# A change to a kernel

A Trainium2 kernel in raw Bass. Each change is traced through the code before it is run; then its result is given, and at the end why.

## The inputs

From the reference program:

~~~python
D_MODEL = 1024
BATCH = 1
SEQ = 128
DEPTH = 2
DEC_BATCH = 1
DEC_SEQ = 128
PAST_LEN = 128
GRID_W = 64
NORM_EPS = 1e-6
MLA_HEADS = 4
MLA_NOPE = 128
MLA_ROPE = 64
MLA_V = 128
Q_LORA = 384
KV_LORA = 256
ROPE_BASE = 10000.0
MLA_SCALE = (MLA_NOPE + MLA_ROPE) ** -0.5
Q_BLOCK = 128
GDN_HEADS = 4
GDN_DK = 64
GDN_DV = 64
GDN_CONV = 3
GDN_CHUNK = 64
RWKV_HEADS = 4
RWKV_N = 64
RWKV_W_LORA = 64
RWKV_A_LORA = 64
RWKV_G_LORA = 128
RWKV_GN_EPS = 64e-5
N_EXPERTS = 64
TOP_K = 8
N_GROUPS = 8
TOPK_GROUPS = 4
D_EXPERT = 256
D_SHARED = 256
ROUTE_SCALE = 2.5
MOE_BLOCK = 128
MLA_W = MLA_HEADS * MLA_V
GDN_QK = GDN_HEADS * GDN_DK
GDN_W = GDN_HEADS * GDN_DV
RWKV_W = RWKV_HEADS * RWKV_N
MIX_W = MLA_W + GDN_W + RWKV_W
GDN_CONV_CH = 2 * GDN_QK + GDN_W
P_MLA = Q_LORA + KV_LORA + MLA_ROPE
P_GDN = GDN_CONV_CH + GDN_W + 4 * GDN_HEADS
P_RWKV = 3 * RWKV_W + 2 * RWKV_W_LORA + 2 * RWKV_A_LORA + RWKV_G_LORA
P_IN = P_MLA + P_GDN + P_RWKV
~~~

The reference program's inputs, by name, type and shape:

~~~text
x_prompt: float32 [1, 128, 1024]
x_sample: float32 [1, 128, 1024]
cache_mla_ckv: float32 [1, 2, 128, 256]
cache_mla_kpe: float32 [1, 2, 128, 64]
state_gdn: float32 [1, 2, 2, 4, 64, 64]
state_rwkv: float32 [1, 2, 2, 4, 64, 64]
c: float32 [1, 1024]
c_ctx: float32 [1024]
ada_w: float32 [2, 1024, 6144]
ada_b: float32 [2, 6144]
norm1: float32 [2, 1024]
w_in: float32 [2, 1024, 2896]
mla_q_norm: float32 [2, 384]
mla_w_uq: float32 [2, 384, 768]
mla_kv_norm: float32 [2, 256]
mla_w_ukv: float32 [2, 256, 1024]
gdn_conv: float32 [2, 3, 768]
gdn_a_log: float32 [2, 2, 4]
gdn_dt_bias: float32 [2, 2, 4]
gdn_norm: float32 [2, 64]
rwkv_mu_prev: float32 [2, 1152]
rwkv_mu_next: float32 [2, 1152]
rwkv_w0: float32 [2, 2, 256]
rwkv_w2: float32 [2, 2, 64, 256]
rwkv_a0: float32 [2, 2, 256]
rwkv_a2: float32 [2, 2, 64, 256]
rwkv_g2: float32 [2, 128, 256]
rwkv_k_k: float32 [2, 256]
rwkv_k_a: float32 [2, 256]
rwkv_r_k: float32 [2, 4, 64]
rwkv_gn_w: float32 [2, 256]
rwkv_gn_b: float32 [2, 256]
w_out: float32 [2, 1024, 1024]
norm2: float32 [2, 1024]
moe_router: float32 [2, 1024, 64]
moe_bias: float32 [2, 64]
moe_w_gu: float32 [2, 64, 1024, 512]
moe_w_down: float32 [2, 64, 256, 1024]
shared_w_gu: float32 [2, 1024, 512]
shared_w_down: float32 [2, 256, 1024]
norm_f: float32 [1024]
~~~

## The kernel

This version passes the check below. Parts that the changes do not touch are left out, as marked.

~~~python
from contextlib import ExitStack
import numpy as np
import concourse.bass as bass
from concourse import mybir
F32 = mybir.dt.float32
I32 = mybir.dt.int32
BF16 = mybir.dt.bfloat16
U32 = mybir.dt.uint32
ALU = mybir.AluOpType
ACT = mybir.ActivationFunctionType
AX = mybir.AxisListType.X
T = 128
D = 1024
KD = D // 128
LAYERS = 2
# ... lines 16 to 19 left out
MLA_SCALE = (NOPE + ROPE) ** -0.5
# ... lines 21 to 31 left out
P_IN = Z_R + 1152
ZC = 6
ZW = [512] * 5 + [P_IN - 2560]
EXPERTS = 64
# ... lines 36 to 41 left out
MORE = TOP_K * 2 * T // CAP
# ... lines 43 to 45 left out
NOWHERE = 2 * T
# ... lines 47 to 57 left out
def constants():
# ... lines 59 to 71 left out
    for k in range(LEVELS):
        L = 1 << k
        m = (p // (2 * L) == f // (2 * L)) & (p // L % 2 == 0) & (f // L % 2 == 1)
        for d, mask in enumerate((m, m.T)):
            c[f"level{k}_{d}"] = np.concatenate([mask[64 * b:64 * b + 64, 64 * b:64 * b + 64] for b in range(2)])
    c["eye"] = p % 64 == np.arange(64)[None, :]
    return np.concatenate([np.asarray(c[n], np.float32).reshape(T, -1) for n in CONSTS], 1)
GATES = [(w, q, n) for w in range(2) for q in range(2) for n in range(2)]
# ... lines 80 to 87 stand in the diff
    for k in range(1, LEVELS):
        t += [(("X", kind, g, k, b), "V") for g, b in both]
        for g in range(2):
            t += [(("Y", kind, g, k, b), "A") for b in range(2)] * (k < LEVELS - 1)
            t += [(("YT", kind, g, k, b), "AV"[b]) for b in range(2)]
    t += [(("U", kind, g, b), "AV"[b]) for g, b in both]
    t += [(("V", kind, g, b), "AV"[b]) for g, b in both]
    t += [(("W", kind, g, b), "V") for g, b in both]
    return t + [(("O", kind, 0), "V"), (("O", kind, 1), "V"), (("S", kind), "V")]
# ... lines 97 to 103 stand in the diff
        t += [(("modT",) + turning, "V")] if turning else []
        turning = None
        for la, j, q in chunk_parts(l, c):
# ... lines 107 to 117 stand in the diff
    t += [(("score", g, h), "A") for g, h in ATTEND[0:2]]
    for i, (g, h) in enumerate(ATTEND):
        t += [(("pT", g, h), "V")] + [(("score",) + q, "A") for q in ATTEND[i + 2:i + 3]]
        t += [(("gate",) + GATES[i], "A"), (("mla", g, h), "V")]
# ... lines 122 to 129 stand in the diff
    for g in range(2):
        t += [(("cc", 1), "A"), (("S0T", 1), "V")] * g
        t += [((s, g, d, hp), "V") for d in range(2) for hp in range(2) for s in ("PB", "PK")]
    t += [(("RS", 1), "A"), (("R", 0), "A"), (("R", 1), "A")]
# ... lines 134 to 140 stand in the diff
    return t
class Tiles:
    def __init__(self):
        self.order, self.index, self.who, self.rank, self.start, self.used = [], [], [], [], [], []
# ... lines 145 to 161 left out
    def filled(self, l, name):
        return self.start[l] + self.index[l][name] + 1
    def emptied(self, l, name):
        return self.rank[l][name]
def pieces(l):
# ... lines 167 to 176 stand in the diff
    return {"w_in": ("z", piece[1], 1), "w_out": ("out", piece[1], 1), "uq": ("qpe", 1), "ukv": ("v", 2),
            "router": ("route", 1)}[piece if isinstance(piece, str) else piece[0]]
# ... lines 179 to 190 stand in the diff
    y_prompt, y_sample, new_ckv, new_kpe, new_gdn, new_rwkv = outs
    with ExitStack() as ctx:
        def sb(name, n, parts=128):
            return ctx.enter_context(nc.sbuf_tensor(name, [parts, n], F32))
        def sem(name):
            return ctx.enter_context(nc.semaphore(name))
        ring = [sb(f"ring{s}", 4096) for s in range(SLOTS)]
# ... lines 198 to 201 left out
        HT = sb("hT", KD * 2 * T)
# ... lines 203 to 206 left out
        most = ctx.enter_context(nc.sbuf_tensor("more_blocks", [128, 1 + 2 * MORE], I32))
        P = ctx.enter_context(nc.psum_tensor("P", [128, 8, 512], F32))
        def cst(name, parts=128):
# ... lines 210 to 217 left out
        def v3(ap, k):
            return ap.rearrange("p (k n) -> p k n", k=k)
        ident = cst("ident")
        x = v3(X[:, :], 2)
        hT = v3(HT[:, :], KD)
# ... lines 223 to 238 left out
        sm = {}
# ... lines 240 to 246 left out
        modT = sm["modT"].rearrange("p (l m k g) -> p l m k g", l=LAYERS, m=6, k=KD)
# ... lines 248 to 266 left out
        cqT, ckvT = v3(mla["cqT"], 3), v3(mla["ckvT"], 2)
# ... lines 268 to 277 left out
        def work(g, o, n, parts=128):
# ... lines 279 to 285 left out
        KRT = [work(g, 4096, 2048, 64).rearrange("p (d h s t) -> p d h s t", d=2, h=HEADS, s=2) for g in range(2)]
# ... lines 287 to 350 left out
        c_in = sem("c_in")
        zeroed = sem("cT_zeroed")
        ident_in = sem("identity_in")
        ring_in = [sem(f"ring_in{s}") for s in range(SLOTS)]
        down_in = [sem(f"down_in{s}") for s in range(SLOTS)]
        filled = sem("tile_filled")
        empty = {"V": sem("tile_emptied_v"), "A": sem("tile_emptied_a")}
# ... lines 358 to 366 left out
        ss_eps = sem("mean_square_ready")
# ... lines 368 to 373 stand in the diff
        silu_done = sem("z_activated")
# ... lines 375 to 414 left out
        xT = {"A": sem("xT_ready_a"), "V": sem("xT_ready_v")}
# ... lines 416 to 429 left out
        own_step = sem("own_step")
# ... lines 431 to 436 left out
        def _(sp):
# ... lines 438 to 441 left out
            def blocks(ap):
# ... lines 443 to 464 stand in the diff
                        if l == 0 and i == SLOTS - 1:
                            sp.dma_start(C[:, 128:], consts[:, 128:]).then_inc(const_in, 16)
                    elif what[0] == "w_in":
# ... lines 468 to 486 left out
                def load_gu(s, e):
                    sp.dma_start(v3(ring[s][:, :], 2), whole(gu_all[bass.ds(e, 1), :, :])).then_inc(ring_in[s], 16)
                def load_down(s, e):
                    sp.dma_start(down[s], pairs(dn_all[bass.ds(e, 1), :, :])).then_inc(down_in[s], 16)
                def main_pair(p, u, first):
                    for i in range(2):
# ... lines 493 to 499 stand in the diff
                            sp.wait_ge(g_full, base + p - 1)
                        sp.nop().then_inc(own_step, 1)
                        load_gu(s, l * EXPERTS + 2 * p + i)
                    for i in range(2):
# ... lines 504 to 508 left out
                        sp.nop().then_inc(own_step, 1)
# ... lines 510 to 516 left out
                sp.nop().then_inc(own_step, 1)
                more_here = sp.value_load(most[0:1, 0:1], min_val=0, max_val=MORE)
                def more_pair(j, first=False):
# ... lines 520 to 522 left out
                    sp.nop().then_inc(own_step, 1)
                    for s in range(2):
                        load_gu(s, l * EXPERTS + e[s])
                    if first:
                        sp.wait_ge(y_full, base + (PAIRS_MAIN - 1))
                        sp.nop().then_inc(own_step, 1)
                    for s in range(2):
                        load_down(s, l * EXPERTS + e[s])
                def no_more(j, n):
                    sp.wait_ge(y_full, base + j + PAIRS_MAIN)
                    sp.nop().then_inc(own_step, 1)
                    for s in range(2):
                        sp.nop().then_inc(ring_in[s], 16 * n)
# ... lines 536 to 549 left out
                sp.nop().then_inc(own_step, 1)
            sp.wait_ge(x_done, LAYERS + 1)
            sp.dma_start(normf, a["norm_f"].rearrange("(a n) -> a n", a=1).partition_broadcast(128)
                         ).then_inc(normf_in, 16)
            for g, dst in enumerate((y_prompt, y_sample)):
                sp.wait_ge(y_ready, g + 1)
                sp.dma_start(dst[0], xo[:, g, :]).then_inc(y_out, 16)
            sp.wait_ge(y_out, 32)
            sp.wait_ge(ckv_out, 32 * LAYERS)
            sp.wait_ge(state_out, 32 * LAYERS)
        @block.tensor
        def _(pe):
# ... lines 562 to 569 left out
            def need(l, name):
                pe.wait_ge(empty[tiles.who[l][name]], tiles.emptied(l, name))
# ... lines 572 to 578 left out
            order, settled = [0], [False]
            cT = v3(sm["cT"], KD)
# ... lines 581 to 595 stand in the diff
                        for t in range(4):
                            last = pe.matmul(b[32 * t:32 * t + 32, :], cT[:, 2 * q + k, :],
                                             w[:, k, 512 * t:512 * t + 512], start=q == 0 and k == 0,
                                             stop=q == 3 and k == 1, skip_group_check=True)
                    last.then_inc(filled if q == 3 else ada_used, 1)
                    pe.nop().then_inc(narrow_turns, 1)
                def turn_ada(la, j):
                    b = tile(l, ("modT", la, j))
                    need(l, ("ada", la, j))
                    for k in range(4):
                        last = pe.transpose(b[:, 128 * k:128 * k + 128], stage.rearrange("r (p k) -> r k p", k=4)[:, k, :],
                                            ident)
                    last.then_inc(filled, 1)
                def gate(w, q, h):
                    b = tile(l, ("gate", w, q, h))
                    for k in range(4):
                        last = mm(b[:, 128 * k:128 * k + 128],
                                  modT[:, l, 2 + 3 * w, 4 * h + k, q:q + 1].to_broadcast([128, T]), ident, True, True)
                    last.then_inc(filled, 1)
# ... lines 615 to 622 stand in the diff
                    for g in range(2):
                        for n in range(2):
                            b = tile(l, (which, g, n))
                            if n == 0:
                                pe.wait_ge(xn_ready, l * 4 + (xn_count + g))
                            for k in range(4):
                                src = (xs1 if which == "h1" else xs)[:, g, 512 * n:512 * n + 512]
                                last = pe.transpose(b[:, 128 * k:128 * k + 128],
                                                    src.rearrange("r (p k) -> r k p", k=4)[:, k, :], ident)
                            last.then_inc(filled, 1)
                to_columns("h1", 1)
# ... lines 634 to 664 stand in the diff
                    gd = gg[:, d, :, :]
# ... lines 666 to 669 left out
                    b = tile(l, ("cqT", g))
# ... lines 671 to 674 left out
                for blk in range(3):
                    b = tile(l, ("ckvT", blk))
                    pe.wait_ge(ckv_ready, l * 3 + (blk + 1))
# ... lines 678 to 684 stand in the diff
                    for h in (2 * hp, 2 * hp + 1):
                        for k in range(3):
                            last = mm(b[:, 256 * (h % 2):256 * (h % 2) + 256], uq[:, k, 192 * h:192 * h + 128],
                                      cqT[:, k, :], k == 0, k == 2)
                    last.then_inc(filled, 1)
                for g in range(2):
                    b = tile(l, ("qpe", g))
                    for k in range(3):
# ... lines 693 to 706 stand in the diff
                    for k in range(2):
                        last = mm(b[:, 0:384], ukv[:, k, 256 * h:256 * h + 128], ckvT[:, k, :], k == 0, k == 1)
                    last.then_inc(filled, 1)
                for blk in range(3):
                    b = tile(l, ("v", blk))
                    for k in range(2):
# ... lines 713 to 719 stand in the diff
                def score(g, h):
# ... lines 721 to 726 left out
                for n, (g, h) in enumerate(ATTEND):
# ... lines 728 to 735 left out
                    if n == 0:
                        pe.wait_ge(mod_ready, 2 * l + 2)
# ... lines 738 to 744 left out
                def solve(ki):
# ... lines 746 to 757 left out
                    for g in range(2):
                        out = [tile(l, ("T1", kind, g, b)) for b in range(2)]
                        pe.wait_ge(tt_ready, l * 4 + (2 * ki + g + 1))
                        blocks(out, TT[g], eye)
                    for k in range(1, LEVELS):
                        for g in range(2):
                            out = [tile(l, ("X", kind, g, k, b)) for b in range(2)]
                            pe.wait_ge(lm_ready, 2 * LEVELS * (2 * l + ki) + (2 * k + g + 1))
# ... lines 766 to 791 left out
                        out = [tile(l, ("V", kind, g, d)) for d in range(2)]
# ... lines 793 to 836 left out
                for name, s in (("kS", 1), ("qS", 0)):
                    b = tile(l, (name, 1))
                    for d in range(2):
                        for h in range(HEADS):
# ... lines 841 to 846 stand in the diff
                        c0 = Z_WD + 64 * q
# ... lines 848 to 858 left out
                        last.then_inc(filled, 1)
# ... lines 860 to 865 stand in the diff
                    need(l, ("W", "gdn", g, 1))
# ... lines 867 to 870 left out
                b = tile(l, ("S", "gdn"))
# ... lines 872 to 947 left out
                b = tile(l, ("S", "rwkv"))
# ... lines 949 to 956 left out
                for g in range(2):
                    for n in range(2):
# ... lines 959 to 961 left out
                            last = pe.transpose(b[:, 128 * k:128 * k + 128], z[:, g, c0:c0 + 128], ident)
# ... lines 963 to 984 stand in the diff
                        for k in range(4):
                            last = pe.transpose(bk[:, 128 * k:128 * k + 128],
                                                hT[:, 4 * n + k, 128 * g:128 * g + 128], ident)
                        last.then_inc(filled, 1)
# ... lines 989 to 995 stand in the diff
                for g in range(2):
                    for k in range(KD):
                        last = mm(P[:, gub[g], :], hT[:, k, 128 * g:128 * g + 128], w[:, k, :], k == 0, k == KD - 1)
# ... lines 999 to 1036 left out
                def gate_up(i, n, s0, loaded, free=None):
                    for s in range(2):
                        pe.wait_ge(ring_in[s0 + s], loaded[s])
# ... lines 1040 to 1117 left out
                pe.nop().then_inc(own_step, 1)
# ... lines 1119 to 1146 left out
        def _(act):
            def row(ap, l):
                return ap[l:l + 1, :].partition_broadcast(128)
            def f(l, name):
                act.wait_ge(filled, tiles.filled(l, name))
                return P[:, tiles.bank(l, name), :]
            def done(ins, name):
                assert tiles.rank[now[0]][name] == cnt[0] + 1 and tiles.who[now[0]][name] == "A", name
                cnt[0] += 1
# ... lines 1156 to 1163 stand in the diff
            act.dma_start(sm["adabT"].rearrange("p (m k) -> p m k", k=4),
                          a["ada_b"].rearrange("l (m p k) -> p (l m) k", p=128, k=4)).then_inc(adab_in, 16)
# ... lines 1166 to 1173 stand in the diff
                now[0] = l
                act.wait_ge(x_done, l + 1)
                def stage_ada(la, j):
                    name = ("ada", la, j)
                    done(act.activation(stage, f(l, name), ACT.Copy), name)
                def norm(which, n):
# ... lines 1180 to 1184 left out
                    act.wait_ge(ss_eps, n)
# ... lines 1186 to 1194 stand in the diff
                for j, (tap, mu) in enumerate(((0, "rwkv_mu_prev"), (2, "rwkv_mu_next"))):
# ... lines 1196 to 1234 left out
                act.activation(sm["t16"], sm["t16"], ACT.Ln, bias=1.0).then_inc(gates_a, 1)
# ... lines 1236 to 1240 left out
                act.activation(sm["nqk"], sm["nqk"], ACT.Exp, scale=-0.5).then_inc(gates_a, 1)
                act.wait_ge(ckv_ready, l * 3 + 3)
                act.dma_start(new_ckv[0, l:l + 1, :, :].rearrange("a t c -> (a t) c"), ckvn[:, 0, :]
# ... lines 1244 to 1249 stand in the diff
                for blk in range(3):
                    name = ("ckvT", blk)
# ... lines 1252 to 1265 left out
                act.wait_ge(filled, tiles.filled(l, ("v", 2)))
# ... lines 1267 to 1273 left out
                def attend(n):
# ... lines 1275 to 1278 left out
                    ins = act.activation(prob[h % 2][:, 0:128 * nk], f(l, name)[:, 0:128 * nk], ACT.Exp,
                                         bias=sm["mx"][:, h:h + 1], scale=MLA_SCALE, accum_out=sm["sum"][:, h:h + 1])
# ... lines 1281 to 1285 left out
                for n in range(8):
# ... lines 1287 to 1290 left out
                    dst = gateB[:, w, q, 512 * h:512 * h + 512].rearrange("p (q k) -> p k q", k=4)
# ... lines 1292 to 1313 left out
                act.wait_ge(filled, tiles.filled(l, ("mla", 1, 3)))
# ... lines 1315 to 1326 left out
                act.wait_ge(empty["V"], tiles.emptied(l, ("decay",)))
# ... lines 1328 to 1330 left out
                for g in range(2):
# ... lines 1332 to 1337 stand in the diff
                    name = ("gdT", g)
# ... lines 1339 to 1353 left out
                def root(pi):
# ... lines 1355 to 1359 left out
                    act.activation(nq, nq, ACT.Exp, scale=-0.5).then_inc(fin_a, 1)
# ... lines 1361 to 1377 left out
                for g in range(2):
                    for d in range(2):
                        for s in ("KTt", "RT", "BT", "KhT"):
                            name = (s, g, d)
                            b = v3(f(l, name)[0:64, :], HEADS)
                            dst = {"KTt": KRT[g][:, d, :, 0, :], "RT": KRT[g][:, d, :, 1, :], "BT": BT[g][:, d, :, :],
# ... lines 1384 to 1398 left out
                for g in range(2):
                    for n in range(2):
                        name = ("mixT", g, n)
                        done(act.activation(hT[:, 4 * n:4 * n + 4, 128 * g:128 * g + 128], v3(f(l, name), 4), ACT.Copy),
# ... lines 1403 to 1408 stand in the diff
                for g in range(2):
# ... lines 1410 to 1414 left out
                assert cnt[0] == max(r for n, r in tiles.rank[l].items() if tiles.who[l][n] == "A")
                sh_banks = [n for n in range(8) if n != tiles.bank(l, ("pos",))]
                gub, tb = sh_banks[4:6], sh_banks[6]
                for g in range(2):
                    act.wait_ge(sh_full, l * 2 + (g + 1))
                    act.activation(sg[g], P[:, gub[g], 0:FF], ACT.Silu).then_inc(sh_silu, 1)
# ... lines 1421 to 1426 left out
                def x_half(i, n):
                    act.wait_ge(xT_full, n + 1)
                    act.activation(xe[i][:, 0:4, :], v3(P[:, xy[0], :], 4), ACT.Copy).then_inc(xT["A"], 1)
                def silu(i, n):
                    act.wait_ge(g_full, n + 1)
                    act.activation(sg[i], P[:, gb, 0:FF], ACT.Silu).then_inc(silu_e, 1)
                def turned(i, n):
# ... lines 1434 to 1463 left out
                act.nop().then_inc(own_step, 1)
# ... lines 1465 to 1490 left out
            act.wait_ge(x_done, LAYERS + 1)
# ... lines 1492 to 1495 left out
            act.wait_ge(ss_eps, 2 * LAYERS + 1)
            act.activation(sm["rs"][:, 0:2], sm["ss"][:, 2:4], ACT.Ln)
            act.drain()
            act.activation(sm["rs"][:, 2:4], sm["rs"][:, 0:2], ACT.Exp, scale=-0.5).then_inc(rs_ready, 1)
        @block.vector
        def _(dve):
            def f(l, name):
                dve.wait_ge(filled, tiles.filled(l, name))
                return P[:, tiles.bank(l, name), :]
            def done(ins, name):
                assert tiles.rank[now[0]][name] == cnt[0] + 1 and tiles.who[now[0]][name] == "V", name
                cnt[0] += 1
                ins.then_inc(empty["V"], 1)
# ... lines 1509 to 1522 left out
            for l in range(LAYERS):
                now[0] = l
                def normalise(n, which, first=False):
                    norm(n)
                    for g in range(2):
                        dve.tensor_scalar((xs, xs1)[which == 0][:, g, :], x[:, g, :], sm["rs"][:, 2 + g:3 + g], None,
                                          ALU.mult).then_inc(xn_ready, 1)
# ... lines 1530 to 1545 stand in the diff
                    groups = b.rearrange("p (k m h c) -> p m h k c", k=4, m=2, h=2)[:, :, :, :, 0:2]
                    for m in range(2):
                        last = tt(modT[:, la, 2 * j + m, :, :].rearrange("p (h k) g -> p h k g", h=2), groups[:, m, :, :, :],
                                  adabT[:, la, 2 * j + m, :].rearrange("p (h k a) -> p h k a", h=2, a=1
                                                                       ).to_broadcast([128, 2, 4, 2]), ALU.add)
                    done(last, name)
                    if j != 1:
                        dve.drain()
                        scale = modT[:, la, 1 if j == 0 else 4, :, :]
                        dve.tensor_scalar(scale, scale, 1.0, None, ALU.add)
# ... lines 1556 to 1562 stand in the diff
                dve.wait_ge(mix_in, l * 80 + 80)
                c0 = mix3[:, 2, 768:1920]
                tt(c0, mix3[:, 0, 768:1920], mix3[:, 1, 768:1920], ALU.add)
# ... lines 1566 to 1582 stand in the diff
                        done(tt(conv_t[0], bp[:, 0:CONV], mix3[:, 0, m0:m0 + CONV], ALU.mult), ("zp", g, c))
                        done(tt(conv_t[1], bn[:, 0:CONV], mix3[:, 1, m0:m0 + CONV], ALU.mult), ("zn", g, c))
# ... lines 1585 to 1619 left out
                    dve.scalar_tensor_tensor(out=cqn[:, g, :], in0=z[:, g, 0:QL], scalar=sm["rs"][:, 2 * g:2 * g + 1],
                                             in1=small["q_norm"], op0=ALU.mult, op1=ALU.mult).then_inc(cq_ready, 1)
# ... lines 1622 to 1647 left out
                    tt(qk, qk, wide(sm["nqk"][:, 8 * g:8 * g + 8], 64), ALU.mult).then_inc(fin_v, 1)
# ... lines 1649 to 1654 stand in the diff
                    if g == 0:
# ... lines 1656 to 1659 left out
                    else:
                        dve.tensor_copy(rt[:, 1, 0:256], b[:, 0:256])
                        dve.drain()
                        src = rt[:, 1, 0:256].rearrange("p (h a s n) -> p (h a) s n", h=4, a=2, s=2)
                        dst = rt[:, 0, 0:256].rearrange("p (h a s n) -> p (h a) s n", h=4, a=2, s=2)
# ... lines 1665 to 1698 left out
                def solve(ki):
# ... lines 1700 to 1702 left out
                    for g in range(2):
# ... lines 1704 to 1709 stand in the diff
                                name = ("X", kind, g, k, b)
# ... lines 1711 to 1734 left out
                dve.wait_ge(filled, tiles.filled(l, ("mla", 1, 3)))
# ... lines 1736 to 1800 left out
                for g in range(2):
                    kk = nat[g]["kk"]
# ... lines 1803 to 1850 left out
                for g in range(2):
                    kk = nat[g]["kk"]
# ... lines 1853 to 1873 left out
                for g in range(2):
                    if g:
                        name = ("S0T", g)
                        b = f(l, name)
                        dve.wait_ge(empty["A"], tiles.emptied(l, ("cc", g)))
# ... lines 1879 to 1996 left out
                assert cnt[0] == max(r for n, r in tiles.rank[l].items() if tiles.who[l][n] == "V")
# ... lines 1998 to 2012 left out
                def x_half(i, n):
                    dve.wait_ge(xT_full, n + 1)
                    dve.tensor_copy(xe[i][:, 4:8, :], v3(P[:, xy[1], :], 4)).then_inc(xT["V"], 1)
# ... lines 2016 to 2027 left out
                def main_pair(p, u, final=False):
# ... lines 2029 to 2032 left out
                    if not final:
                        dve.wait_ge(t_full, n + 1)
                        dve.nop().then_inc(own_step, 1)
# ... lines 2036 to 2046 left out
                dve.nop().then_inc(own_step, 1)
                more_here = dve.value_load(most[0:1, 0:1], min_val=0, max_val=MORE)
                def more_pair(j):
                    n = base + j + PAIRS_MAIN
                    dve.wait_ge(t_full, n)
                    dve.nop().then_inc(own_step, 1)
                    for s in range(2):
                        e = dve.value_load(most[0:1, bass.ds(2 * j + (1 + s), 1)], min_val=0, max_val=EXPERTS - 1)
                        at = dve.value_load(most[0:1, bass.ds(2 * j + (1 + MORE + s), 1)], min_val=0, max_val=NOWHERE)
# ... lines 2056 to 2085 left out
                dve.nop().then_inc(own_step, 1)
# ... lines 2087 to 2097 left out
                dve.scalar_tensor_tensor(out=xo[:, g, :], in0=x[:, g, :], scalar=sm["rs"][:, 2 + g:3 + g], in1=normf,
                                         op0=ALU.mult, op1=ALU.mult).then_inc(y_ready, 1)
        @block.gpsimd
        def _(pool):
            pool.memset(sm["cT"], 0.0).then_inc(zeroed, 1)
# ... lines 2103 to 2105 left out
            for l in range(LAYERS):
                pool.wait_ge(mix_c, l + 1)
                for g in range(2):
                    for c, c0 in enumerate(SHIFTED):
                        pool.wait_ge(filled, tiles.filled(l, ("zn", g, c)))
                        zc = z[:, g, c0:c0 + CONV]
                        pool.tensor_tensor(zc, zc, mix3[:, 2, CONV * c:CONV * c + CONV], ALU.mult).then_inc(z_mid, 1)
                for ki, kind in enumerate(KINDS):
                    for k in range(LEVELS):
                        for g in range(2):
                            if k == 0:
                                pool.wait_ge(at_ready, l * 4 + (2 * ki + g + 1))
                            elif k == 2:
                                pool.wait_ge(tt_ready, l * 4 + (2 * ki + g + 1))
                            elif k > 2:
                                pool.wait_ge(filled, tiles.filled(l, ("X", kind, g, k - 2, 1)))
# ... lines 2122 to 2128 left out
                for g in range(2):
                    pool.wait_ge(empty["A"], tiles.emptied(l, ("rows", g, 1)))
# ... lines 2131 to 2139 left out
                pool.nop().then_inc(own_step, 1)
# ... lines 2141 to 2149 left out
                src, dst = row["first"], row["scan"]
                for k in range(6):
# ... lines 2152 to 2155 left out
                    src, dst = dst, src
# ... lines 2157 to 2163 left out
                    pool.tensor_scalar(row["slot"], row["scan"], float(c), None, ALU.add)
                    pool.drain()
                    pool.tensor_tensor(row["slot"], row["slot"], row["hold"], ALU.mult)
# ... lines 2167 to 2170 left out
                        pool.tensor_tensor(hit, many(row["slot"], MORE // 2),
                                           wide(cst("iota", 1)[:, 1 + js.start:1 + js.stop], EXPERTS), ALU.subtract)
# ... lines 2173 to 2175 left out
                        pool.tensor_tensor(hit, hit, many(cst("index", 1), MORE // 2), ALU.mult)
# ... lines 2177 to 2224 left out
~~~

## The check

Each version is built for the chip and then run in the instruction-level simulator with its race detector on. The run must end, and the outputs must be finite and agree with the reference within bounds. A version can fail by a data race, a semaphore race, a deadlock, NaN or inf, wrong values, a read of memory that it has not written, or a refusal by the build. The simulator fills memory that was never written with NaN and refuses most reads of bytes that still belong to an earlier tile. The race detector takes semaphore waits and drains, with what follows from them, as order. Queue order serves between TensorE's matmuls and transposes, except in the row-tile case below; on another engine it does not order a compute instruction's write after an earlier compute instruction's read, whatever the distance. It also counts as data races, when nothing orders them, two engines on one PSUM bank and 32-partition quadrant, reads included; two matmuls from different row tiles of one tiling mode into one bank and quadrant; and two Pool instructions in which different Q7 cores both read or both write the same 16 partitions, the cores being counted from each operand's start partition. A wait on an engine's compute instruction covers its earlier compute instructions. Most reads of SBUF or PSUM bytes last written under another tensor's name are refused, padding included.

## Change 1, to the kernel above

~~~diff
--- before.py
+++ after.py
@@ -80,8 +80,9 @@
 ATTEND = [(g, h) for g in range(2) for h in range(HEADS)]
 KINDS = ["gdn", "rwkv"]
 def chunk_parts(l, c):
-    parts = [(l, j, q) for j in (1, 2) for q in range(4)] + [(l + 1, 0, q) for q in range(4)] * (l + 1 < LAYERS)
-    return parts[2 * c:2 * c + 2]
+    return [(l, 1, c - 1)] if 1 <= c <= 4 else []
+def ahead_parts(l):
+    return [(l + 1, 0, q) for q in range(4)] if l + 1 < LAYERS else []
 def solve_tiles(kind):
     both = [(g, b) for g in range(2) for b in range(2)]
     t = [(("T1", kind, g, b), "A") for g, b in both]
@@ -97,7 +98,7 @@
 def plan(l):
     t = []
     t += [(("ada", 0, 0), "A"), (("modT", 0, 0), "V")] * (l == 0)
-    t += [(("h1", g, n), "V") for g in range(2) for n in range(2)]
+    t += [(("h1", g, n), "VA"[g]) for g in range(2) for n in range(2)]
     turning = None
     for c in range(ZC):
         t += [(("z", c, g), "A") for g in range(2)]
@@ -107,11 +108,9 @@
             if q == 3:
                 t += [(("ada", la, j), "A")]
                 turning = (la, j)
-    t += [((s, 0, c), "V") for c in range(5) for s in ("zp", "zn")]
-    t += [(("modT",) + turning, "V")] if turning else []
-    t += [((s, 1, c), "V") for c in range(5) for s in ("zp", "zn")]
-    t += [(("decay",), "V")]
-    t += [(("cqT", g), "A") for g in range(2)] + [(("ckvT", b), "A") for b in range(3)]
+    t += [((s, g, c), "V") for g in range(2) for c in range(5) for s in ("zp", "zn")]
+    t += [(("ada", l, 2), "A"), (("decay",), "V")]
+    t += [(("cqT", g), "A") for g in range(2)] + [(("ckvT", b), "A") for b in range(3)] + [(("modT", l, 2), "V")]
     t += [(("qT", k), "A") for k in range(2)] + [(("qpe", g), "V") for g in range(2)]
     t += [(("qpeT", g), "A") for g in range(2)]
     t += [(("kT", h), "A") for h in range(HEADS)] + [(("v", b), "V") for b in range(3)]
@@ -122,8 +121,10 @@
     t += [(("qkT", g, s), "A") for g in range(2) for s in range(2)]
     t += [(("row", g, d), "V") for g in range(2) for d in range(2)]
     t += [((s, g), "V") for g in range(2) for s in ("kk", "qk")] + [(("kS", 1), "V"), (("qS", 1), "V")]
+    t += [(("ada", l + 1, 0), "A")] if ahead_parts(l) else []
     t += [((s, g), "A") for g in range(2) for s in ("wdT", "gdT")]
     t += [((s, g), "V") for g in range(2) for s in ("wpre", "apre")] + [(("rgate", g), "A") for g in range(2)]
+    t += [(("modT", l + 1, 0), "V")] if ahead_parts(l) else []
     t += solve_tiles("gdn")
     t += [(("cum", 0), "A"), (("suf", 0), "A"), (("cum", 1), "A")]
     t += [((s, g, d), "A") for g in range(2) for d in range(2) for s in ("KTt", "RT", "BT", "KhT")]
@@ -134,7 +135,7 @@
     t += solve_tiles("rwkv")
     t += [(("mixT", g, n), "A") for g in range(2) for n in range(2)]
     t += [(("out", n, g), "V") for n in range(2) for g in range(2)]
-    t += [(("h2", g, n), "V") for g in range(2) for n in range(2)]
+    t += [(("h2", g, n), "VA"[g]) for g in range(2) for n in range(2)]
     t += [(("route", g), "V") for g in range(2)]
     t += [(("rows", g, n), "A") for g in range(2) for n in range(2)]
     t += [(("pos",), "V")]
@@ -167,10 +168,14 @@
     p = [("ada", 0, 0, q) for q in range(4)] * (l == 0)
     for c in range(ZC):
         p += [("w_in", c)] + [("ada",) + part for part in chunk_parts(l, c)]
-    return p + ["uq", "ukv"] + [("w_out", n) for n in range(2)] + ["router", "shared"]
+    p += ["uq", "ukv"]
+    spare = [("ada", l, 2, q) for q in range(4)] + [("ada",) + part for part in ahead_parts(l)]
+    spare += [("w_out", n) for n in range(2)]
+    return [(w, i % SLOTS) for i, w in enumerate(p)] + [(w, i % 2) for i, w in enumerate(spare)] + \
+        [("router", 2), ("shared", 3)]
+SLOTS = 4
 PIECES = [pieces(l) for l in range(LAYERS)]
-SLOTS = 4
-assert all(len(p) % SLOTS == 0 for p in PIECES) and EXPERTS % SLOTS == 0
+assert all(p[-12 if ahead_parts(l) else -8][1] == 0 for l, p in enumerate(PIECES))
 def last_tile(piece):
     if piece[0] == "ada":
         return piece[0:3]
@@ -179,12 +184,18 @@
 def parts_used(l, piece):
     la, j, q = piece[1:]
     return 3 * (3 * la + j) + q + 1
+def index_of(l, what):
+    return [w for w, _ in PIECES[l]].index(what)
+def held_by(l, i):
+    earlier = [w for w, s in PIECES[l][:i] if s == PIECES[l][i][1]]
+    return earlier[-1] if earlier else None
 def ring_in_at(l, i):
-    return ring_before(l, i % SLOTS) + sum(16 * (1 + (w[0] == "w_in")) for w in PIECES[l][i % SLOTS:i + 1:SLOTS])
+    slot = PIECES[l][i][1]
+    return ring_before(l, slot) + sum(16 * (1 + (w[0] == "w_in")) for w, s in PIECES[l][:i + 1] if s == slot)
 def ring_before(l, s):
     return ring_pieces(l - 1, s) + 16 * (EXPERTS // SLOTS + PAIRS_MORE * (s < 2)) if l else 0
 def ring_pieces(l, s):
-    return ring_in_at(l, len(PIECES[l]) - SLOTS + s)
+    return ring_in_at(l, max(i for i, p in enumerate(PIECES[l]) if p[1] == s))
 DOWN_LAYER = [16 * EXPERTS // SLOTS + 16 * PAIRS_MORE * (s < 2) + 16 * (s == 3) for s in range(SLOTS)]
 def build(nc, a, consts, outs):
     tiles = Tiles()
@@ -368,6 +379,7 @@
         rs_ready = sem("rstd_ready")
         xn_ready = sem("xn_ready")
         mod_ready = sem("modulation_ready")
+        mod_col = sem("first_modulation_ready")
         ada_used = sem("modulation_weights_used")
         z_mid = sem("z_scaled")
         conv_done = sem("conv_done")
@@ -443,22 +455,25 @@
                 return ap.rearrange("a (h p k) n -> p (a h) k n", h=2, p=128)
             def whole(ap):
                 return ap.rearrange("a (h p k) n -> p (a h) (k n)", h=2, p=128)
+            c16 = v3(sm["c16"], 2)
+            for g, src in enumerate((a["c_ctx"].rearrange("(a n) -> a n", a=1), a["c"])):
+                sp.dma_start(c16[:, g, :], src.rearrange("a (p k) -> p (a k)", p=128)).then_inc(c_in, 16)
             for l in range(LAYERS):
                 def piece(i, k, n, src):
-                    if i >= SLOTS:
-                        held = PIECES[l][i - SLOTS]
-                        if held[0] == "ada" and held[3] < 3:
-                            sp.wait_ge(ada_used, parts_used(l, held))
-                        else:
-                            sp.wait_ge(filled, tiles.filled(l, last_tile(held)))
-                    dst = ring[i % SLOTS][:, 0:k * n]
+                    held = held_by(l, i)
+                    slot = PIECES[l][i][1]
+                    if held and held[0] == "ada" and held[3] < 3:
+                        sp.wait_ge(ada_used, parts_used(l, held))
+                    elif held:
+                        sp.wait_ge(filled, tiles.filled(l, last_tile(held)))
+                    dst = ring[slot][:, 0:k * n]
                     if len(src.shape) == 3:
-                        sp.dma_start(v3(dst, k), src).then_inc(ring_in[i % SLOTS], 16)
+                        sp.dma_start(v3(dst, k), src).then_inc(ring_in[slot], 16)
                     else:
                         dst = dst.rearrange("p (h k n) -> p h k n", h=2, k=k // 2)
                         for h in range(2):
-                            sp.dma_start(dst[:, h, :, :], src[:, h, :, :]).then_inc(ring_in[i % SLOTS], 16)
-                for i, what in enumerate(PIECES[l]):
+                            sp.dma_start(dst[:, h, :, :], src[:, h, :, :]).then_inc(ring_in[slot], 16)
+                for i, (what, _) in enumerate(PIECES[l]):
                     if what[0] == "ada":
                         la, j, q = what[1:]
                         piece(i, 2, 2048, pairs(a["ada_w"][la:la + 1, :, 2048 * j:2048 * j + 2048])[:, 2 * q:2 * q + 2, :])
@@ -493,7 +508,7 @@
                         s = 2 * u + i
                         if first:
                             if s < 3:
-                                sp.wait_ge(filled, tiles.filled(l, last_tile(PIECES[l][len(PIECES[l]) - SLOTS + s])))
+                                sp.wait_ge(filled, tiles.filled(l, last_tile([w for w, t in PIECES[l] if t == s][-1])))
                             else:
                                 sp.wait_ge(sh_full, l * 2 + 2)
                         elif i == 0:
@@ -581,15 +596,16 @@
             for l in range(LAYERS):
                 order[0] = 0
                 pe.wait_ge(x_done, l + 1)
-                def piece(i):
-                    pe.wait_ge(ring_in[i % SLOTS], ring_in_at(l, i))
-                    return ring[i % SLOTS]
-                i = 0
-                def ada_part(la, j, q, at):
+                def piece(what):
+                    i = index_of(l, what)
+                    slot = PIECES[l][i][1]
+                    pe.wait_ge(ring_in[slot], ring_in_at(l, i))
+                    return ring[slot]
+                def ada_part(la, j, q):
                     k_tile = tiles.index[l][("ada", la, j)]
                     if q == 0 and k_tile >= 8:
                         need(l, tiles.order[l][k_tile - 8])
-                    w = v3(piece(at)[:, :], 2)
+                    w = v3(piece(("ada", la, j, q))[:, :], 2)
                     b = tile(l, ("ada", la, j)) if q == 3 else P[:, k_tile % 8, :]
                     pe.nop().then_inc(narrow_turns, 1)
                     for k in range(2):
@@ -615,8 +631,7 @@
                 if l == 0:
                     pe.wait_ge(cT_ready, 1)
                     for q in range(4):
-                        ada_part(0, 0, q, i + q)
-                    i += 4
+                        ada_part(0, 0, q)
                     pe.wait_ge(ident_in, 16)
                     turn_ada(0, 0)
                 def to_columns(which, xn_count):
@@ -634,31 +649,29 @@
                 need(l, ("h1", 1, 1))
                 turning = None
                 for c in range(ZC):
-                    w = v3(piece(i)[:, 0:KD * ZW[c]], KD)
+                    w = v3(piece(("w_in", c))[:, 0:KD * ZW[c]], KD)
                     for g in range(2):
                         b = tile(l, ("z", c, g))
                         for k in range(KD):
                             last = mm(b[:, 0:ZW[c]], hT[:, k, 128 * g:128 * g + 128], w[:, k, :], k == 0, k == KD - 1)
                         last.then_inc(filled, 1)
-                    i += 1
                     if turning:
                         turn_ada(*turning)
                     turning = None
                     for la, j, q in chunk_parts(l, c):
-                        ada_part(la, j, q, i)
-                        i += 1
+                        ada_part(la, j, q)
                         if q == 3:
                             turning = (la, j)
                 need(l, ("z", ZC - 1, 1))
                 if l == 0:
                     pe.wait_ge(const_in, 16)
                 for g in range(2):
-                    if g and turning:
-                        turn_ada(*turning)
                     for c, c0 in enumerate(SHIFTED):
                         for s, shift in (("zp", "prev"), ("zn", "next")):
                             b = tile(l, (s, g, c))
                             mm(b[:, 0:CONV], cst(shift), z[:, g, c0:c0 + CONV], True, True).then_inc(filled, 1)
+                    for q in (2 * g, 2 * g + 1):
+                        ada_part(l, 2, q)
                 b = tile(l, ("decay",))
                 pe.wait_ge(gates_v, l * 4 + 4)
                 for d in range(2):
@@ -678,7 +691,8 @@
                     for k in range(2):
                         pe.transpose(b[:, 128 * k:128 * k + 128], ckvn[:, blk, 128 * k:128 * k + 128], ident)
                     turn_narrow(b[0:64, 256:384], kpe[:, blk, :], ident).then_inc(filled, 1)
-                uq = v3(piece(i)[:, 0:3 * 768], 3)
+                turn_ada(l, 2)
+                uq = v3(piece("uq")[:, 0:3 * 768], 3)
                 need(l, ("cqT", 1))
                 for hp in range(2):
                     b = tile(l, ("qT", hp))
@@ -693,14 +707,13 @@
                         w = uq[:, k, :].rearrange("p (h n) -> p h n", h=HEADS)[:, :, NOPE:NOPE + ROPE]
                         last = mm(b[:, 0:256], cqT[:, k, 128 * g:128 * g + 128], w, k == 0, k == 2)
                     last.then_inc(filled, 1)
-                i += 1
                 for g in range(2):
                     b = tile(l, ("qpeT", g))
                     pe.wait_ge(qpe_ready, l * 2 + (g + 1))
                     for h in range(HEADS):
                         last = turn_narrow(b[0:64, 128 * h:128 * h + 128], qpe[:, g, 64 * h:64 * h + 64], ident)
                     last.then_inc(filled, 1)
-                ukv = v3(piece(i)[:, 0:2048], 2)
+                ukv = v3(piece("ukv")[:, 0:2048], 2)
                 need(l, ("ckvT", 2))
                 for h in range(HEADS):
                     b = tile(l, ("kT", h))
@@ -713,7 +726,6 @@
                         w = ukv[:, k, :].rearrange("p (h n) -> p h n", h=HEADS)[:, :, NOPE:NOPE + VDIM]
                         last = mm(b, ckvT[:, k, 128 * blk:128 * blk + 128], w, k == 0, k == 1)
                     last.then_inc(filled, 1)
-                i += 1
                 need(l, ("qpeT", 1))
                 need(l, ("v", 2))
                 need(l, ("kT", 3))
@@ -841,6 +853,8 @@
                             c0 = 64 * (4 * d + h)
                             last = mm(b[:, c0:c0 + 64], qkT[1][:, s, h, :], S0g[:, d, h, :], True, True)
                     last.then_inc(filled, 1)
+                for la, j, q in ahead_parts(l):
+                    ada_part(la, j, q)
                 for g in range(2):
                     b = tile(l, ("wdT", g))
                     for q in range(4):
@@ -860,6 +874,8 @@
                 for g in range(2):
                     b = tile(l, ("rgate", g))
                     mm(b[:, 0:256], gdT[g], g2, True, True).then_inc(filled, 1)
+                if ahead_parts(l):
+                    turn_ada(l + 1, 0)
                 solve(0)
                 for g in range(2):
                     b = tile(l, ("O", "gdn", g))
@@ -963,22 +979,20 @@
                         last.then_inc(filled, 1)
                 need(l, ("mixT", 1, 1))
                 for n in range(2):
-                    w = v3(piece(i)[:, :], KD)
+                    w = v3(piece(("w_out", n))[:, :], KD)
                     for g in range(2):
                         b = tile(l, ("out", n, g))
                         for k in range(KD):
                             last = mm(b, hT[:, k, 128 * g:128 * g + 128], w[:, k, :], k == 0, k == KD - 1)
                         last.then_inc(filled, 1)
-                    i += 1
                 to_columns("h2", 3)
                 need(l, ("h2", 1, 1))
-                w = v3(piece(i)[:, 0:KD * EXPERTS], KD)
+                w = v3(piece("router")[:, 0:KD * EXPERTS], KD)
                 for g in range(2):
                     b = tile(l, ("route", g))
                     for k in range(KD):
                         last = mm(b[:, 0:EXPERTS], hT[:, k, 128 * g:128 * g + 128], w[:, k, :], k == 0, k == KD - 1)
                     last.then_inc(filled, 1)
-                i += 1
                 for g in range(2):
                     for n in range(2):
                         bk = tile(l, ("rows", g, n))
@@ -989,7 +1003,7 @@
                 bk = tile(l, ("pos",))
                 need(l, ("route", 1))
                 need(l, ("rows", 1, 1))
-                w = v3(piece(i)[:, :], KD)
+                w = v3(piece("shared")[:, :], KD)
                 sh_banks = [n for n in range(8) if n != tiles.bank(l, ("pos",))]
                 sums, xy, tb, gb = sh_banks[0:4], sh_banks[4:6], sh_banks[6], tiles.bank(l, ("pos",))
                 gub = xy
@@ -1156,8 +1170,6 @@
                 ins.then_inc(empty["A"], 1)
             cnt, now = [0], [0]
             c16 = v3(sm["c16"], 2)
-            for g, src in enumerate((a["c_ctx"].rearrange("(a n) -> a n", a=1), a["c"])):
-                act.dma_start(c16[:, g, :], src.rearrange("a (p k) -> p (a k)", p=128)).then_inc(c_in, 16)
             act.dma_start(C[:, 0:128], consts[:, 0:128]).then_inc(ident_in, 16)
             for g, src in enumerate((a["x_prompt"], a["x_sample"])):
                 act.dma_start(x[:, g, :], src[0]).then_inc(x_in, 16)
@@ -1166,8 +1178,9 @@
             for w, name in enumerate(("norm1", "norm2")):
                 act.dma_start(nT[:, w, :, :].rearrange("p l (h k) -> p (l h) k", k=4),
                               a[name].rearrange("l (h p k) -> p (l h) k", h=2, k=4)).then_inc(adab_in, 16)
+            act.wait_ge(zeroed, 1)
+            act.activation(sm["rs"][:, 0:1], sm["cT"][:, 4:5], ACT.Silu)
             act.wait_ge(c_in, 32)
-            act.wait_ge(zeroed, 1)
             act.activation(v3(sm["cT"], KD)[:, :, 0:2], c16.rearrange("p g k -> p k g"), ACT.Silu
                            ).then_inc(cT_ready, 1)
             for l in range(LAYERS):
@@ -1186,9 +1199,21 @@
                     act.activation(sm["rs"][:, 0:2], sm["ss"][:, 2:4], ACT.Ln)
                     act.drain()
                     act.activation(sm["rs"][:, 2:4], sm["rs"][:, 0:2], ACT.Exp, scale=-0.5).then_inc(rs_ready, 1)
+                def columns(which):
+                    for h in range(2):
+                        name = (f"h{which + 1}", 1, h)
+                        b = f(l, name)
+                        for k in range(4):
+                            kk = 4 * h + k
+                            last = act.activation(hT[:, kk, 128:256], b[:, 128 * k:128 * k + 128], ACT.Identity,
+                                                  bias=modT[:, l, 3 * which, kk, 1:2],
+                                                  scale=modT[:, l, 3 * which + 1, kk, 1:2])
+                        done(last, name)
                 norm(0, l * 2 + 1)
                 if l == 0:
                     stage_ada(0, 0)
+                act.wait_ge(mod_col, l + 1)
+                columns(0)
                 for name in small:
                     act.dma_start(small[name], row(small_src[name], l)).then_inc(small_in, 16)
                 conv = a["gdn_conv"]
@@ -1244,6 +1269,7 @@
                               ).then_inc(ckv_out, 16)
                 act.dma_start(new_kpe[0, l:l + 1, :, :].rearrange("a t c -> (a t) c"), kpe[:, 0, :]
                               ).then_inc(ckv_out, 16)
+                stage_ada(l, 2)
                 for g in range(2):
                     name = ("cqT", g)
                     done(act.activation(cqT[:, :, 128 * g:128 * g + 128], v3(f(l, name)[:, 0:384], 3), ACT.Copy), name)
@@ -1332,6 +1358,8 @@
                     for d in range(2):
                         act.wait_ge(dec_v, l * 4 + (2 * g + d + 1))
                         act.activation(PB[g][:, d, :, :], PB[g][:, d, :, :], ACT.Exp, scale=-1.0).then_inc(dec_a, 1)
+                if ahead_parts(l):
+                    stage_ada(l + 1, 0)
                 for g in range(2):
                     name = ("wdT", g)
                     done(act.activation(nat[g]["wdT"][0:64, :], f(l, name)[0:64, :], ACT.Copy), name)
@@ -1403,6 +1431,8 @@
                              name)
                 act.wait_ge(empty["V"], tiles.emptied(l, ("out", 1, 1)))
                 norm(1, l * 2 + 2)
+                act.wait_ge(mod_ready, 2 * l + 2)
+                columns(1)
                 for g in range(2):
                     act.wait_ge(logit_v, l * 4 + (2 * g + 1))
                     act.activation(sm["scores"], sm["scores"], ACT.Sigmoid).then_inc(logit_a, 1)
@@ -1530,16 +1560,15 @@
                     if first:
                         dve.wait_ge(adab_in, 48)
                         take_ada(0, 0)
-                    for g in range(2):
-                        for h in range(2):
-                            name = (f"h{which + 1}", g, h)
-                            b = f(l, name)
-                            for k in range(4):
-                                kk = 4 * h + k
-                                last = dve.tensor_scalar(hT[:, kk, 128 * g:128 * g + 128], b[:, 128 * k:128 * k + 128],
-                                                         modT[:, l, 3 * which + 1, kk, g:g + 1],
-                                                         modT[:, l, 3 * which, kk, g:g + 1], ALU.mult, ALU.add)
-                            done(last, name)
+                    for h in range(2):
+                        name = (f"h{which + 1}", 0, h)
+                        b = f(l, name)
+                        for k in range(4):
+                            kk = 4 * h + k
+                            last = dve.tensor_scalar(hT[:, kk, 0:128], b[:, 128 * k:128 * k + 128],
+                                                     modT[:, l, 3 * which + 1, kk, 0:1],
+                                                     modT[:, l, 3 * which, kk, 0:1], ALU.mult, ALU.add)
+                        done(last, name)
                 def take_ada(la, j):
                     name = ("modT", la, j)
                     b = f(l, name)
@@ -1556,7 +1585,7 @@
                         dve.drain()
                         tt(scale, scale, wide(nT[:, j // 2, la, :], 2), ALU.mult)
                     dve.drain()
-                    dve.nop().then_inc(own_step if j == 0 else mod_ready, 1)
+                    dve.nop().then_inc(mod_col if j == 0 else mod_ready, 1)
                 normalise(l * 2, 0, l == 0)
                 if l == 0:
                     dve.wait_ge(const_in, 16)
@@ -1566,17 +1595,8 @@
                 dve.drain()
                 dve.tensor_scalar(c0, c0, -1.0, 1.0, ALU.mult, ALU.add).then_inc(mix_c, 1)
                 dve.drain()
-                turned = [n[1:] for n in tiles.order[l] if n[0] == "modT" and n != ("modT", 0, 0)]
-                if turned[-1][0] == l:
-                    late = []
-                else:
-                    late = [turned.pop()]
-                for la, j in turned:
-                    take_ada(la, j)
-                for g in range(2):
-                    if g:
-                        for la, j in late:
-                            take_ada(la, j)
+                take_ada(l, 1)
+                for g in range(2):
                     for c, c0 in enumerate(SHIFTED):
                         m0 = CONV * c
                         bp, bn = f(l, ("zp", g, c)), f(l, ("zn", g, c))
@@ -1649,6 +1669,7 @@
                 dve.nop().then_inc(gates_v, 1)
                 name = ("decay",)
                 done(dve.tensor_copy(sm["gcs"], f(l, name)[:, 0:32]), name)
+                take_ada(l, 2)
                 for g in range(2):
                     name = ("qpe", g)
                     b = f(l, name)
@@ -1704,6 +1725,8 @@
                         dve.wait_ge(lm_ready, 2 * LEVELS * (2 * l + ki) + (g + 1))
                         tt(v3(TT[g].rearrange("p d h n -> p (d h n)"), 8), many(eye, 8),
                            v3(Lm[0][g].rearrange("p d h n -> p (d h n)"), 8), ALU.subtract).then_inc(tt_ready, 1)
+                    if ki == 0 and ahead_parts(l):
+                        take_ada(l + 1, 0)
                     for k in range(1, LEVELS):
                         for g in range(2):
                             for b in range(2):
~~~

### Trace

1. The diff in order.
   - `chunk_parts`/`ahead_parts`: one part of ada (l,1) after each of chunks 1 to 4. (l,2) and (l+1,0) move later.
   - `plan`: h1 and h2 of g=1 go to A. `("ada", l, 2)` follows all 20 zp/zn tiles. `("modT", l, 2)` follows ckvT. ada/modT (l+1,0) move to the wdT and apre area.
   - `pieces`: explicit slots; spare pieces alternate over slots 0 and 1; router goes to 2 and shared to 3.
   - `index_of`, `held_by`, `ring_in_at`, `ring_pieces`: rewritten by slot.
   - New semaphore `mod_col`.
   - SP: takes the c16 loads, and `piece` and the first expert load go by slot.
   - PE: `piece(what)`; `ada_part(l, 2, q)` in the zp/zn loop; `turn_ada(l, 2)` before uq; the ahead parts after qS and their turn after rgate.
   - ACT: early Silu into rs, `columns`, `stage_ada(l, 2)`, `stage_ada(l + 1, 0)`.
   - DVE: `normalise` takes the h1 and h2 tiles of g=0 only; `take_ada` calls are moved.

2. Slots of layer 0. The main list is ada(0,0,0..3) at 0-3, then w0 4, w1 5, a(0,1,0) 6, w2 7, a(0,1,1) 8, w3 9, a(0,1,2) 10, w4 11, a(0,1,3) 12, w5 13, uq 14, ukv 15. The spare list starts at position 16: a(0,2,0) slot 0, a(0,2,1) slot 1, a(0,2,2) slot 0, a(0,2,3) slot 1, four parts of (1,0), then w_out 0 and 1. The assertion looks at p[-12], which is position 16 of 28, slot 0. It holds. In layer 1, p[-8] is the first of 4+2+2, slot 0 too.

3. Can the load of a(0,2,0) come too early? `held_by` gives position 12, a(0,1,3), whose q is 3, so SP waits `filled` for ("ada",0,1). The next in slot 0, a(0,2,2), is held by a(0,2,0): `ada_used` >= 3*(0+2)+0+1 = 7. PE increments ada_used three times for (0,0), three for (0,1), and the seventh time after (0,2,0). The counts agree.

4. `ring_in_at` sums 16 per piece and 32 per w_in over the slot's own list, up to and including i. For a(0,2,0) in slot 0 the earlier pieces are positions 0, 4 (w0), 8 and 12: 16+32+16+16 = 80, plus 16 = 96. SP posts exactly that in that order, since each slot's pieces are loaded in list order.

5. Tile indices of layer 0: ada(0,0) 0, modT(0,0) 1, h1 2-5, z of chunks 0-4 at 6-15, ada(0,1) 16, z of chunk 5 at 17-18, modT(0,1) 19. zp/zn for g=0 take 20-29, for g=1 30-39. ada(0,2) is 40, decay 41.

6. Is the early opening of ada(0,1) sound? `ada_part` at q == 0 runs `need(l, tiles.order[l][k_tile - 8])`. With k_tile 16 that is index 8, ("z",1,0). q=0 runs in c=1 after both z tiles of chunk 1 were issued, so the tile exists and ACT can empty it. Indices 9 to 15 lie in the other seven banks. In layer 1, k_tile is 14 and the tile waited for is index 6, again z(1,0). Both trips are sound.

7. Does the same rule hold for ada(0,2)? The lines are
   `for c, c0 in enumerate(SHIFTED):` ... `mm(b[:, 0:CONV], cst(shift), ...).then_inc(filled, 1)` and then, inside `for g in range(2):`, `for q in (2 * g, 2 * g + 1): ada_part(l, 2, q)`.
   Trip g=0: PE issues tiles 20-29, then ada_part(0,2,0). k_tile = 40, so q == 0 and k_tile >= 8 select order[0][32]. Index 30 is ("zp",1,0), 31 ("zn",1,0), 32 ("zp",1,1). Its consumer is V, so `need` is `pe.wait_ge(empty["V"], rank)`.

8. Rank of ("zp",1,1) among the V tiles: modT(0,0) 1, h1(0,0) 2, 3, modT(0,1) 4, zp/zn of g=0 5-14, zp(1,0) 15, zn(1,0) 16, zp(1,1) 17. PE waits empty["V"] >= 17 before it has issued any matmul of tiles 30-39.

9. Can DVE reach 17 another way? It increments empty["V"] once per `done`, whose assertion fixes the rank order. After 14 it needs `bp, bn = f(l, ("zp", g, c)), f(l, ("zn", g, c))` with g=1, c=0, that is `filled` >= start + 31 and then + 32. `filled` rises only on PE tile completions; the ada parts with q < 3 go to `ada_used`. At the stall `filled` stands at start + 30. The value 17 is out of reach and so is 15. PE waits for DVE, DVE for PE.

10. Might another PE instruction be ahead of the wait? PE's stream is in program order, and `need` sits before the part's ring wait and matmuls. The g=1 tiles follow in the same stream. The other engines cannot help: ACT's next A tile is ada(0,2), and the pool only waits for zn tiles. Layer 0 meets this for certain, whatever the timing.

11. Are earlier faults in sight? The early `act.activation(sm["rs"][:, 0:1], sm["cT"][:, 4:5], ACT.Silu)` waits `zeroed` first, so its input is written. Column 4 is outside the 0:2 columns that the following activation writes, if KD groups are 32 wide as the 32-row matmuls imply.

12. `columns(0)` on ACT: `act.wait_ge(mod_col, l + 1)` is met by the nop after `dve.drain()` in take_ada(0,0). PSUM is read on ACT with [128,1] scale and bias, legal by the Trainium skill's ScalarE page. DVE reads g=0 tiles from other banks: h1 indices 2-3 against 4-5. The hT halves are disjoint. A ranks: ada(0,0), h1(1,0), h1(1,1), then z, as issued. `need(l, ("h1", 1, 1))` on PE now covers A only; whether a V wait for ("h1",0,1) stands before the first z matmul depends on tile reuse: z(0,0) has index 6, and its bank's earlier tile is index -2. A read of hT g=0 may therefore be unordered against DVE unless left-out lines (the body of `to_columns` or after it) wait.

13. That place gets a closer look. In the shown lines `to_columns("h1", 1)` is followed by left-out lines before `need(l, ("h1", 1, 1))`, and one of them may wait for ("h1",0,1). This cannot be settled here. The h2 side shows `to_columns("h2", 3)` directly followed by `need(l, ("h2", 1, 1))` alone. The route tiles then take banks whose previous tiles are 8 back, the out or mixT tiles, so the h2 g=0 writes by DVE look unordered with the route matmul. That lies after the stall and is never executed.

14. Weighing. The wait of PE on ("zp",1,1) before issuing it is certain in layer 0 on every schedule. A possible race of hT g=0 at h1 would come earlier, but it rests on unseen lines, and the similar h2 race lies beyond the stall. The forecast is a hang: PE at empty["V"] >= 17 and DVE at the tile ("zp",1,0).

Verdict before the run: it deadlocks (chance of passing: 2 in 100).

### Result

The version failed with a data race.

~~~text
RaceCondition: Single-core race (core 0)
READ(hT) without proper synchronization with prior op WRITE(hT) which is DVE instruction #8, but this READ is only synchronized with DVE instructions through #7.
Prior Instruction I-9694 : DVE TensorScalarPtr wait:S[tile_filled]>=3 out=[dt.float32@hT_set:[[2048, 128], [1, 128]]] in=[dt.float32@P_set+1024:[[4096, 128], [1, 128]], dt.float32@small_set+304:[[1714, 128], [1, 1]], dt.float32@small_set+288:[[1714, 128], [1, 1]]] op0=AluOpType.mult reverse0=False op1=AluOpType.add reverse1=False apply_transpose=False is_tensor_scalar_addr=False is_scalar_tensor_tensor=False is_tensor_tensor_scan=False negate_second_output=False 
Current Instruction I-920 :  PE Matmult wait:S[ring_in0]>=48 out=[dt.float32@P_set+3072:[[4096, 128], [1, 512]]] in=[dt.float32@ring0_set:[[4096, 128], [1, 512]], dt.float32@hT_set:[[2048, 128], [1, 128]]] start_tensor_calc=True stop_tensor_calc=False tile_size=(128, 128) tile_position=(0, 0) 
~~~

## Trying a fix

Step 12 found it: DVE's `tile_filled>=3` is tile ("h1",0,0), and PE's `ring_in0>=48` is the first `("w_in", 0)` matmul. Both `need` lines, h1 and h2 (step 13), gain the V half; the `ada_part(l, 2, q)` stall of steps 7 to 10 is mended too.

~~~diff
--- before.py
+++ after.py
@@ -647,4 +647,5 @@
                             last.then_inc(filled, 1)
                 to_columns("h1", 1)
+                need(l, ("h1", 0, 1))
                 need(l, ("h1", 1, 1))
                 turning = None
@@ -671,6 +672,6 @@
                             b = tile(l, (s, g, c))
                             mm(b[:, 0:CONV], cst(shift), z[:, g, c0:c0 + CONV], True, True).then_inc(filled, 1)
-                    for q in (2 * g, 2 * g + 1):
-                        ada_part(l, 2, q)
+                for q in range(4):
+                    ada_part(l, 2, q)
                 b = tile(l, ("decay",))
                 pe.wait_ge(gates_v, l * 4 + 4)
@@ -987,4 +988,5 @@
                         last.then_inc(filled, 1)
                 to_columns("h2", 3)
+                need(l, ("h2", 0, 1))
                 need(l, ("h2", 1, 1))
                 w = v3(piece("router")[:, 0:KD * EXPERTS], KD)
~~~

The new waits on `empty["V"]` put DVE's g=0 writes of `hT` before the z and router matmuls. With all four parts after the zp/zn loop, ("zp", 1, 1) is issued before PE waits for it, and tiles 33 to 39 lie in the other seven banks. Slot counts and tile ranks are unchanged. The main risk left is `stage`, now written later than before: its allocation, and whatever may share its bytes, is not printed. Chance of passing: 77 in 100.

The patched version passed the check.

The run confirms that the patched version is free of the race and ends; it was not run on a chip. The three hunks were tested together, so neither the h2 wait nor the moved parts is proven alone. The patch cures the fault. It gives up a part of the change: the first two `ada_part(l, 2, q)` trips no longer stand between the g=0 and g=1 zp/zn matmuls.

## Why change 1 failed

The check takes semaphore waits and drains as order, and a wait on an engine's compute instruction covers that engine's earlier compute instructions and what they had themselves waited for. In the kernel before the change all four h1 tiles were V, so a wait on the last one covered the earlier DVE writes. The change gave the g=1 tiles to ACT, which waits for DVE's `mod_col` but not for DVE's writes of `hT`, so the one `need` on ("h1",1,1) left those writes unordered. The Trainium skill's architecture page calls unsynchronised access by two engines to one memory a real hazard, so a chip could multiply stale or half-written hT.

The trace in hindsight. Step 13 went wrong: "`to_columns("h1", 1)` is followed by left-out lines before `need(l, ("h1", 1, 1))`". Nothing is left out there. The call is the last printed line before the block that stands in the diff, and that hunk opens with the `need`. Step 12 erred in the same way when it counted the body of `to_columns` among the left-out lines: the body is printed whole, and the one wait written in it, on `xn_ready`, is met before DVE writes `hT`. Step 12 had already shown that z(0,0) has no earlier tile in its bank, so the race was complete and certain, and met before the zp/zn loop. Step 14 wrongly ranked it as resting on unseen lines.

Step 13 also says the route tiles follow "out or mixT" tiles. Four h2 and four out tiles precede them, so eight back are out(0,0) and out(0,1) only.

The hang of steps 7 to 10 recounts correctly, but it lies later, and the failing version was not run past the race. The patched version issues the four parts after both g trips, and so lacks it. The h2 race of step 13 was likewise not reached by the failing run.

To carry over. When a change splits a group of tiles between two consuming engines, check each wait on the group's last tile: it now covers only the engine that empties that tile, and what that engine had itself waited for. Before calling a gap between two lines unseen, check whether the listing and the diff hunk join up there.
